# A change to a kernel

A Trainium2 kernel in Tile. Each change is traced through the code before it is run; then its result is given, and at the end why.

## The inputs

From the reference program:

~~~python
D_MODEL = 1024
BATCH = 1
SEQ = 256
DEPTH = 2
CONV_WIDTH = 512
CONV_A_K = 3
N_HEADS = 8
HEAD_DIM = 64
ATTN_WIDTH = N_HEADS * HEAD_DIM
ROT_DIM = HEAD_DIM // 4
ROPE_THETA = 500000.0
MOBA_BLOCK = 256
MOBA_TOPK = 3
Q_CHUNK = 64
LRU_WIDTH = 512
LRU_BLOCKS = 8
LRU_BLOCK_DIM = LRU_WIDTH // LRU_BLOCKS
CONV_C_K = 4
LRU_C = 8.0
N_BRANCHES = 3
IN_COLS = 3 * CONV_WIDTH + 3 * ATTN_WIDTH + 2 * LRU_WIDTH + N_BRANCHES * D_MODEL
D_FF = 2816
N_EXPERTS = 8
TOP_K = 2
EXPERT_FF = 3584
EPS = 1e-6
NEG = -1e30
kernel_name = "hybrid_gated_conv_moba_rglru_moe"
_drawn_inputs = setup_inputs
def setup_inputs(seed: int = 0) -> dict:
    key = jax.random.key(seed)
    ks = iter(jax.random.split(key, 32))
    L = DEPTH
    n_dense = (DEPTH + 1) // 2
    n_moe = DEPTH // 2
    def nrm(shape, fan_in):
        return jax.random.normal(next(ks), shape, jnp.float32) * (fan_in ** -0.5)
    def gain(shape):
        return 1.0 + 0.02 * jax.random.normal(next(ks), shape, jnp.float32)
    def bias(shape):
        return 0.02 * jax.random.normal(next(ks), shape, jnp.float32)
    a0 = jax.random.uniform(next(ks), (L, LRU_WIDTH), jnp.float32, 0.9, 0.999)
    return {
        "x": jax.random.normal(next(ks), (BATCH, SEQ, D_MODEL), jnp.float32),
        "norm_mix": gain((L, D_MODEL)),
        "w_in": nrm((L, D_MODEL, IN_COLS), D_MODEL),
        "conv_a_w": nrm((L, CONV_A_K, CONV_WIDTH), CONV_A_K),
        "wo_a": nrm((L, CONV_WIDTH, D_MODEL), CONV_WIDTH),
        "q_norm": gain((L, HEAD_DIM)),
        "k_norm": gain((L, HEAD_DIM)),
        "wo_b": nrm((L, ATTN_WIDTH, D_MODEL), ATTN_WIDTH),
        "conv_c_w": nrm((L, CONV_C_K, LRU_WIDTH), CONV_C_K),
        "conv_c_b": bias((L, LRU_WIDTH)),
        "rg_w_r": nrm((L, LRU_BLOCKS, LRU_BLOCK_DIM, LRU_BLOCK_DIM), LRU_BLOCK_DIM),
        "rg_b_r": bias((L, LRU_WIDTH)),
        "rg_w_i": nrm((L, LRU_BLOCKS, LRU_BLOCK_DIM, LRU_BLOCK_DIM), LRU_BLOCK_DIM),
        "rg_b_i": bias((L, LRU_WIDTH)),
        "rg_lambda": jnp.log(a0 / (1.0 - a0)),
        "wo_c": nrm((L, LRU_WIDTH, D_MODEL), LRU_WIDTH),
        "w_o": nrm((L, D_MODEL, D_MODEL), D_MODEL),
        "norm_ffn": gain((L, D_MODEL)),
        "ffn_w_gate": nrm((n_dense, D_MODEL, D_FF), D_MODEL),
        "ffn_w_up": nrm((n_dense, D_MODEL, D_FF), D_MODEL),
        "ffn_w_down": nrm((n_dense, D_FF, D_MODEL), D_FF),
        "moe_router": nrm((n_moe, D_MODEL, N_EXPERTS), D_MODEL),
        "moe_w_gate": nrm((n_moe, N_EXPERTS, D_MODEL, EXPERT_FF), D_MODEL),
        "moe_w_up": nrm((n_moe, N_EXPERTS, D_MODEL, EXPERT_FF), D_MODEL),
        "moe_w_down": nrm((n_moe, N_EXPERTS, EXPERT_FF, D_MODEL), EXPERT_FF),
    }
def setup_inputs(seed=0):
    import zlib
    import numpy as np
    out = dict(_drawn_inputs(seed))
    spreads = {}
    factors = {'q_norm': 4.356, 'k_norm': 6.474, 'rg_b_r': 8.0, 'rg_b_i': 6.767}
    for name, (base, spread) in spreads.items():
        noise = np.random.default_rng([zlib.crc32(name.encode()), seed]).standard_normal(out[name].shape)
        drawn = base * np.exp(spread * noise) if base else spread * noise
        out[name] = __import__('jax').numpy.asarray(drawn.astype(out[name].dtype))
    for name, factor in factors.items():
        out[name] = (out[name] * factor).astype(out[name].dtype)
    return out
~~~

## The kernel

This version passes the check below.

~~~python
from collections import deque
import numpy as np
import concourse.bass as bass
import concourse.tile as tile
from concourse import mybir
from concourse._compat import with_exitstack
F32 = mybir.dt.float32
FR = mybir.dt.float32r
I32 = mybir.dt.int32
AF = mybir.ActivationFunctionType
OP = mybir.AluOpType
AX = mybir.AxisListType
PSUM = bass.MemoryType.PSUM
P = 128
D = 1024
KT = 8
S = 256
L = 2
NH = 8
NE = 8
F1 = 2816
FT1 = F1 // P
F2 = 3584
NC2 = F2 // 512
EPS = 1e-6
CAP = 128
RAWS = 6
AHEAD = 2
RATE = 1.25
MRATE = 0.34
TURN = 5
K_ID, K_SUT, K_IOTA, K_MASK = 0, 128, 256, 384
K_COS = 640
K_SIN = 896
K_HSEL = 1152
K_TRI = 1154
K_N = 1218
Q_NM = 0
Q_NF = 16
Q_CA = 32
Q_CC = 56
Q_CB = 88
Q_BR = 96
Q_BI = 104
Q_LAM = 112
Q_QK = 120
Q_RT = 128
Q_N = 192
SWAP = list(range(8, 16)) + list(range(8)) + list(range(16, 32))
XA, BA, CA, QQ, KK, VV, XC, GC, GATE = range(9)
def _b(ap, pos, shape):
    return ap.unsqueeze(pos).to_broadcast(shape)
@with_exitstack
def trunk(ctx, tc, xt, cst, par, rgw, w_in, w_br, w_o, f_gu, f_d, m_g, m_u, m_d, out):
    nc = tc.nc
    dve, act, pe = nc.vector, nc.scalar, nc.tensor
    const = ctx.enter_context(tc.tile_pool(name="const", bufs=1))
    state = ctx.enter_context(tc.tile_pool(name="state", bufs=1))
    raws = ctx.enter_context(tc.tile_pool(name="raws", bufs=6))
    parts = ctx.enter_context(tc.tile_pool(name="parts", bufs=3))
    acts = ctx.enter_context(tc.tile_pool(name="acts", bufs=2))
    xs = [state.tile([P, 4, S], F32, tag=f"x{i}", name=f"x{i}") for i in range(2)]
    def xk(k):
        return xs[k // 4][:, k % 4]
    def x2(k):
        return xs[k // 4][:, k % 4:k % 4 + 2]
    par_t = const.tile([P, Q_N], F32, name="par_t")
    cst_t = const.tile([P, K_N], F32, name="cst_t")
    ones = const.tile([P, P], F32, name="ones")
    nc.gpsimd.memset(ones, 1.0)
    act.dma_start(par_t, par)
    for j in range(4):
        nc.sync.dma_start(x2(2 * j), xt[:, 2 * j:2 * j + 2])
    ident = cst_t[:, K_ID:K_ID + P]
    sut = cst_t[:, K_SUT:K_SUT + P]
    iota = cst_t[:, K_IOTA:K_IOTA + P]
    mask = cst_t[:, K_MASK:K_MASK + 256]
    cosT = cst_t[:, K_COS:K_COS + 256]
    sinT = cst_t[:, K_SIN:K_SIN + 256]
    hsel = cst_t[:, K_HSEL:K_HSEL + 2]
    tri = cst_t[:, K_TRI:K_TRI + 64].rearrange("p (a b) -> p a b", a=8)
    router = par_t[:, Q_RT:Q_RT + 64].rearrange("p (k e) -> p k e", k=KT)
    eps_t = const.tile([P, 1], F32, name="eps_t")
    dve.memset(eps_t, EPS)
    act.activation(const.tile([P, 1], F32, name="warm"), eps_t, AF.Square)
    sp2 = const.tile([P, 8], F32, name="sp2")
    sp4 = const.tile([P, 8], F32, name="sp4")
    hb = const.tile([P, 16], F32, name="hb")
    def softplus_consts():
        lam = par_t[:, Q_LAM:Q_LAM + 8]
        dve.tensor_scalar(hb, par_t[:, Q_BR:Q_BR + 16], 0.5, None, OP.mult)
        t = [const.tile([P, 8], F32, name=f"spt{i}") for i in range(5)]
        a, e, s, q, w = t
        dve.tensor_scalar(a, lam, -1.0, None, OP.mult)
        dve.tensor_tensor(a, a, lam, OP.max)
        act.activation(e, a, AF.Exp, scale=-1.0)
        dve.tensor_scalar(s, e, 2.0, None, OP.add)
        dve.reciprocal(s, s)
        dve.tensor_tensor(s, s, e, OP.mult)
        dve.tensor_tensor(q, s, s, OP.mult)
        dve.memset(w, 1.0 / 15)
        for n in (13, 11, 9, 7, 5, 3, 1):
            dve.tensor_tensor(w, w, q, OP.mult)
            dve.tensor_scalar(w, w, 1.0 / n, None, OP.add)
        dve.tensor_tensor(w, w, s, OP.mult)
        dve.tensor_scalar(a, lam, -1.0, 0.0, OP.mult, OP.max)
        dve.tensor_scalar(w, w, 2.0, None, OP.mult)
        dve.tensor_tensor(w, w, a, OP.add)
        dve.tensor_scalar(sp2, w, -2.0, None, OP.mult)
        dve.tensor_scalar(sp4, w, -4.0, None, OP.mult)
    U, H = 1024, 2048
    def load(raw, src, o, n, pieces=1):
        n = min(n - o, H)
        step = n // pieces
        for i in range(0, n, step):
            nc.sync.dma_start(raw[:, i:i + step], src[:, o + i:o + i + step])
        return raw
    def unit():
        return raws.tile([P, H], F32, tag="raw", name="raw")
    def tiles(src, n, new=unit, pieces=1):
        st = {}
        def get(i):
            o = i * U
            if o % H == 0:
                st["raw"] = load(new(), src, o, n, pieces)
            return split(st["raw"], o % H, min(U, n - o))
        return get
    def split(raw, o, n):
        hi = parts.tile([P, U], FR, tag="whi", name="whi")
        lo = parts.tile([P, U], FR, tag="wlo", name="wlo")
        r = raw[:, o:o + n]
        act.copy(hi[:, :n], r)
        dve.tensor_tensor(lo[:, :n], r, hi[:, :n].bitcast(F32), OP.subtract)
        return hi, lo
    def mm3(ps, wh, wl, at, xh, xl, first, last):
        n = len(xh)
        for k in range(n):
            w = wh[:, (at + k) * P:(at + k + 1) * P]
            pe.matmul(ps, w, xh[k], start=first and k == 0, stop=False)
            pe.matmul(ps, w, xl[k], start=False, stop=False)
        for k in range(n):
            pe.matmul(ps, wl[:, (at + k) * P:(at + k + 1) * P], xh[k], start=False, stop=last and k == n - 1)
    def split_act(hi, lo, src, scale=None):
        if scale is None:
            act.copy(hi, src)
            dve.tensor_tensor(lo, src, hi.bitcast(F32), OP.subtract)
        else:
            act.activation(hi, src, AF.Copy, scale=scale)
            dve.scalar_tensor_tensor(lo, src, scale, hi.bitcast(F32), OP.mult, OP.subtract)
    def two(shape, name):
        t = acts.tile([P, 2] + shape[1:], FR, tag="hx", name=name)
        return t[:, 0], t[:, 1]
    psums = []
    def bank(tag, bufs, name):
        return psums[-1].tile([P, 512], F32, tag=tag, bufs=bufs, name=name)
    def bank2(tag, bufs, name):
        return bank(tag, bufs, name).rearrange("p (a b) -> p a b", a=2)
    class Flow:
        def __init__(self):
            self.ahead = deque()
            self.queue = deque()
            self.lag = []
            self.rate, self.due = 1.0, 0.0
        def push(self, *fs):
            self.queue.extend(fs)
        def soon(self, *fs):
            self.lag.extend(fs)
        def settle(self):
            while self.lag:
                lag, self.lag = self.lag, []
                for f in lag:
                    f()
        def flush(self, n=None):
            while self.queue and (n is None or n > 0):
                self.queue.popleft()()
                n = None if n is None else n - 1
        def until(self, mark):
            while mark not in done:
                self.queue.popleft()()
        def step(self, prep, mm):
            self.ahead.append((prep(), mm))
            if len(self.ahead) > AHEAD:
                self.run()
        def run(self):
            w, mm = self.ahead.popleft()
            lag, self.lag = self.lag, []
            mm(w)
            for f in lag:
                f()
            self.due = min(self.due + self.rate, 3.0)
            self.flush(int(self.due))
            self.due -= int(self.due)
        def end(self):
            while self.ahead:
                self.run()
    flow = Flow()
    done = set()
    def blocks(src, nk, xs, evac, pieces=1, single=False):
        st = {}
        get = tiles(src, nk * 512, pieces=pieces)
        def mm(i):
            def f(w):
                xh, xl = ([x[:, k] for k in range(nk)] if not isinstance(x, list) else x for x in xs())
                hi, lo = w
                n = U // (nk * P)
                for b in range(n):
                    blk_ = i * n + b
                    if blk_ % 2 == 0 or single:
                        st["ps"] = bank2("mm", 3, "ps_mm")
                    mm3(st["ps"][:, blk_ % 2], hi, lo, b * nk, xh, xl, True, True)
                    if single:
                        evac(blk_, st["ps"][:, blk_ % 2])
                    elif blk_ % 2 == 1:
                        evac(blk_ // 2, st["ps"])
            return f
        for i in range(nk * 512 // U):
            flow.step(lambda i=i: get(i), mm(i))
    class Norm:
        def __init__(self, col):
            self.g = par_t[:, col:col + KT]
            self.xh, self.xl = two([P, KT, S], "xg")
            self.ps = bank("sm", 3, "ps_st")
        def pair(self, j):
            self.split(j)
            self.square(j)
            if j == 3:
                flow.soon(self.sums, self.finish)
        def split(self, j):
            for k in (2 * j, 2 * j + 1):
                split_act(self.xh[:, k], self.xl[:, k], xk(k), self.g[:, k:k + 1])
        def square(self, j):
            sq = acts.tile([P, 2, S], F32, tag="sq", bufs=2, name="sq")
            act.activation(sq, x2(2 * j), AF.Square)
            if j == 0:
                self.sq = sq
            else:
                dve.tensor_tensor(self.sq, self.sq, sq, OP.add)
        def sums(self):
            for b in range(2):
                pe.matmul(self.ps[:, :S], ones, self.sq[:, b], start=b == 0, stop=b == 1)
        def finish(self):
            rstd = acts.tile([P, S], F32, tag="rstd", name="rstd")
            act.activation(rstd, self.ps[:, :S], AF.Sqrt, bias=eps_t, scale=1.0 / D)
            dve.reciprocal(rstd, rstd)
            self.rstd, self._rb = rstd, _b(rstd, 1, [P, 2, S])
        @property
        def rb(self):
            return self._rb
        def raw_parts(self):
            return self.xh, self.xl
        def parts(self):
            return self.hh, self.hl
        def normed(self):
            def one(j):
                def f():
                    if j == 0:
                        self.hh, self.hl = two([P, KT, S], "xn")
                    t = acts.tile([P, 2, S], F32, tag="sq", bufs=2, name="xr")
                    dve.tensor_tensor(t, x2(2 * j), self.rb, OP.mult)
                    for b in range(2):
                        k = 2 * j + b
                        split_act(self.hh[:, k], self.hl[:, k], t[:, b], self.g[:, k:k + 1])
                return f
            return [one(j) for j in range(4)]
    class Norms:
        def __init__(self, col):
            self.col = col
        def pair(self, j):
            if j == 0:
                self.norm = Norm(self.col)
            self.norm.pair(j)
    def mixer(l, norm, mp):
        def t2(name, bufs=2, dt=F32):
            return mp.tile([P, 2, S], dt, tag=name, bufs=bufs, name=name)
        rg_t = mp.tile([P, 2, 4, P], F32, tag="rg", name="rg")
        flow.push(lambda: nc.sync.dma_start(rg_t, rgw[l]))
        late, lateA = [], []
        xcp = mp.tile([P, 4, S + 3], F32, tag="xcp", name="xcp")
        nc.gpsimd.memset(xcp[:, :, 0:3], 0.0)
        xcv = [t2("xcv") for _ in range(2)]
        gl = [t2("gl") for _ in range(2)]
        ccw = par_t[:, Q_CC + 16 * l:Q_CC + 16 * l + 16].rearrange("p (k b) -> p k b", k=4)
        ccb = par_t[:, Q_CB + 4 * l:Q_CB + 4 * l + 4]
        def ev_xc(j, ps):
            act.copy(xcp[:, 2 * j:2 * j + 2, 3:S + 3], ps)
            def conv():
                for b in range(2):
                    f = 2 * j + b
                    o = xcv[j][:, b]
                    act.activation(o, xcp[:, f, 3:S + 3], AF.Identity, bias=ccb[:, f:f + 1], scale=ccw[:, 3, f:f + 1])
                    for k in range(3):
                        dve.scalar_tensor_tensor(o, xcp[:, f, k:k + S], ccw[:, k, f:f + 1], o, OP.mult, OP.add)
            late.append(conv)
        def ev_gc(j, ps):
            g = gl[j]
            act.copy(g, ps)
            def gelu():
                w = t2("gt", 3)
                act.activation(w, g, AF.Square, scale=0.044715 ** 0.5)
                dve.scalar_tensor_tensor(w, w, 1.0, g, OP.add, OP.mult)
                act.activation(w, w, AF.Tanh, scale=0.7978845608028654)
                dve.scalar_tensor_tensor(g, w, 1.0, g, OP.add, OP.mult)
            late.append(gelu)
        co = {}
        def recur(j):
            st = {}
            def gates():
                z = [bank2("sm", 3, "ps_z") for _ in range(2)]
                tr, ti = t2("l1", 1), t2("l2", 1)
                for i, t in ((0, tr), (1, ti)):
                    for b in range(2):
                        pe.matmul(z[i][:, b], rg_t[:, i, 2 * j + b], xcv[j][:, b], start=True, stop=True)
                    for b in range(2):
                        c = 8 * i + 4 * l + 2 * j + b
                        act.activation(t[:, b], z[i][:, b], AF.Tanh, bias=hb[:, c:c + 1], scale=0.5)
                st.update(tr=tr, ti=ti)
            def decay():
                tr, ti = st["tr"], st["ti"]
                a, w = t2("l3", 1), t2("l4", 1)
                for b in range(2):
                    f = 4 * l + 2 * j + b
                    act.activation(a[:, b], tr[:, b], AF.Exp, bias=sp4[:, f:f + 1], scale=sp4[:, f:f + 1])
                    act.activation(tr[:, b], tr[:, b], AF.Tanh, bias=sp2[:, f:f + 1], scale=sp2[:, f:f + 1])
                dve.scalar_tensor_tensor(w, a, 1.0, tr, OP.add, OP.mult)
                dve.tensor_scalar(w, w, 0.0, None, OP.min)
                dve.tensor_scalar(a, w, 1.0, None, OP.add)
                dve.scalar_tensor_tensor(w, a, 1.0, w, OP.add, OP.mult)
                dve.scalar_tensor_tensor(ti, ti, 1.0, xcv[j], OP.add, OP.mult)
                act.activation(w, w, AF.Sqrt, scale=-1.0)
                st.update(a=a, w=w)
            def scan():
                a, w, ti, tr = st["a"], st["w"], st["ti"], st["tr"]
                dve.tensor_tensor(ti, ti, w, OP.mult)
                for b in range(2):
                    dve.tensor_tensor_scan(tr[:, b], a[:, b], ti[:, b], 0.0, op0=OP.mult, op1=OP.add)
                dve.scalar_tensor_tensor(ti, gl[j], 0.25, tr, OP.mult, OP.mult)
                if j == 0:
                    co["h"] = mp.tile([P, 4, S], FR, tag="brh", bufs=2, name="ch")
                    co["l"] = mp.tile([P, 4, S], FR, tag="brl", bufs=2, name="cl")
                split_act(co["h"][:, 2 * j:2 * j + 2], co["l"][:, 2 * j:2 * j + 2], ti)
                if j == 1:
                    done.add(f"c{l}")
            return [gates, decay, scan]
        cv = {}
        qk = [[None] * 2 for _ in range(2)]
        ps_st = bank("at", 2, "ps_q")
        ps_s = ps_st[:, 0:32].rearrange("p (i t h) -> p i t h", i=2, t=2)
        def ev_qk(i):
            gain = par_t[:, Q_QK + 4 * l + 2 * i:Q_QK + 4 * l + 2 * i + 2]
            def ev(j, ps):
                sh = t2("gt", 3)
                sq = t2("gt", 3)
                r = mp.tile([P, 2, S], F32, tag=f"qk{i}{j}", name=f"qk{i}{j}")
                act.activation(sq, ps, AF.Square)
                dve.stream_shuffle(sh, ps, SWAP)
                dve.scalar_tensor_tensor(r, ps, gain[:, 0:1], _b(cosT, 1, [P, 2, S]), OP.mult, OP.mult)
                def sums():
                    for b in range(2):
                        for tt in range(2):
                            f = 2 * j + b
                            pe.matmul(ps_s[:, i, tt, 2 * f:2 * f + 2], sq[:, b, tt * P:tt * P + P], hsel, start=True, stop=True)
                flow.soon(sums)
                dve.scalar_tensor_tensor(sh, sh, gain[:, 1:2], _b(sinT, 1, [P, 2, S]), OP.mult, OP.mult)
                dve.tensor_tensor(r, r, sh, OP.add)
                qk[i][j] = r
            return ev
        rqk = mp.tile([P, 2, 2, 8], F32, tag="rqk", name="rqk")
        rq = rqk[:, 0]
        def qk_stats():
            act.activation(rqk, ps_s, AF.Sqrt, bias=eps_t)
            dve.reciprocal(rqk, rqk)
            kx = mp.tile([P, 2, 8, 64], F32, tag="xcp", name="kx")
            for t in range(2):
                act.copy(kx[:, t], _b(rqk[:, 1, t], 2, [P, 8, 64]))
            cv["kx"] = kx
        def k_scale(j):
            def f():
                pk = bank2("sm", 3, "ps_k")
                for b in range(2):
                    f_ = 2 * j + b
                    for t in range(2):
                        w = cv["kx"][:, t, 2 * f_:2 * f_ + 2].rearrange("p h d -> p (h d)")
                        pe.matmul(pk[:, b, t * P:t * P + P], w, ident, start=True, stop=True)
                dve.tensor_tensor(qk[1][j], qk[1][j], pk, OP.mult)
            return f
        v = mp.tile([P, 2, 512], F32, tag="v", name="v")
        def values():
            st = {}
            get = tiles(w_in[l, VV], 4096)
            def mm(i):
                def f(w):
                    hi, lo = w
                    if i == 0:
                        st["ps"] = [bank("mm", 3, "ps_v") for _ in range(2)]
                    hh, hl = norm.raw_parts()
                    for t in range(2):
                        ts = slice(t * P, t * P + P)
                        for xs, w in ((hh, hi), (hl, hi), (hh, lo)):
                            for k in (2 * i, 2 * i + 1):
                                o = (k % 2) * 512
                                pe.matmul(st["ps"][t], xs[:, k, ts], w[:, o:o + 512], start=k == 0 and w is hi and xs is hh,
                                          stop=k == KT - 1 and w is lo)
                    if i == 3:
                        ps, rt = bank("sm", 3, "ps_t"), mp.tile([P, 2], F32, tag="rt", name="rt")
                        for t in range(2):
                            pe.matmul(ps[:, t:t + 1], norm.rstd[:, t * P:t * P + P], ident[:, 0:1], start=True, stop=True)
                        dve.tensor_copy(rt, ps[:, 0:2])
                        for t in range(2):
                            act.activation(v[:, t], st["ps"][t], AF.Copy, scale=rt[:, t:t + 1])
                return f
            for i in range(4):
                flow.step(lambda i=i: get(i), mm(i))
        def ev_xa(j, ps):
            if j == 0:
                cv["xa"] = [t2("xa") for _ in range(2)]
                cv["ua"] = mp.tile([P, 4, S + 2], F32, tag="ua", name="ua")
                nc.gpsimd.memset(cv["ua"][:, :, 0:2], 0.0)
                cv["ah"] = mp.tile([P, 4, S], FR, tag="brh", bufs=2, name="ah")
                cv["al"] = mp.tile([P, 4, S], FR, tag="brl", bufs=2, name="al")
            dve.tensor_tensor(cv["xa"][j], ps, norm.rb, OP.mult)
        caw = par_t[:, Q_CA + 12 * l:Q_CA + 12 * l + 12].rearrange("p (k b) -> p k b", k=3)
        def ev_ca(j, ps):
            ua, xa = cv["ua"], cv["xa"]
            dve.tensor_tensor(ua[:, 2 * j:2 * j + 2, 2:S + 2], xa[j], ps, OP.mult)
            def conv():
                for b in range(2):
                    f = 2 * j + b
                    o = xa[j][:, b]
                    act.activation(o, ua[:, f, 2:S + 2], AF.Copy, scale=caw[:, 2, f:f + 1])
                    for k in range(2):
                        dve.scalar_tensor_tensor(o, ua[:, f, k:k + S], caw[:, k, f:f + 1], o, OP.mult, OP.add)
            def out():
                dve.tensor_tensor(xa[j], xa[j], cv["ba", j], OP.mult)
                split_act(cv["ah"][:, 2 * j:2 * j + 2], cv["al"][:, 2 * j:2 * j + 2], xa[j])
                if j == 1:
                    done.add(f"a{l}")
            lateA.extend([conv, out])
        def ev_ba(j, ps):
            cv["ba", j] = t2(f"l{j + 1}", 1)
            dve.tensor_tensor(cv["ba", j], ps, norm.rb, OP.mult)
        bo = {}
        def pair(f):
            hv = [slice(64 * i, 64 * i + 64) for i in range(2)]
            spans = ((0, slice(0, 128)), (1, slice(128, 384)))
            st = {}
            def scores():
                pss = [bank("at", 2, "ps_s") for _ in range(2)]
                q, k = qk[0][f // 2][:, f % 2], qk[1][f // 2][:, f % 2]
                for i, ps in enumerate(pss):
                    pe.matmul(ps[:, 0:128], q[hv[i], 0:128], k[hv[i], 0:128], start=True, stop=True)
                for i, ps in enumerate(pss):
                    pe.matmul(ps[:, 128:384], q[hv[i], 128:256], k[hv[i]], start=True, stop=True)
                st["sm"] = []
                for i, ps in enumerate(pss):
                    h = 2 * f + i
                    sm = mp.tile([P, 384], F32, tag="sm", bufs=4, name="sm")
                    mx = mp.tile([P, 6], F32, tag="mx", bufs=4, name="mx")
                    for t, sl in spans:
                        dve.tensor_tensor_reduce(sm[:, sl], ps[:, sl], mask[:, 128:256] if t == 0 else mask, rq[:, t, h:h + 1], -3e38,
                                                 OP.add, OP.max, mx[:, t:t + 1])
                    dve.tensor_scalar(mx[:, 0:2], mx[:, 0:2], -0.125, None, OP.mult)
                    for t, sl in spans:
                        act.activation(sm[:, sl], sm[:, sl], AF.Exp, bias=mx[:, t:t + 1], scale=0.125,
                                       accum_out=mx[:, 2 + t:3 + t])
                    dve.reciprocal(mx[:, 4:6], mx[:, 2:4])
                    for t, sl in spans:
                        act.activation(sm[:, sl], sm[:, sl], AF.Copy, scale=mx[:, 4 + t:5 + t])
                    st["sm"].append(sm)
            def turn():
                st["pT"] = []
                for sm in st["sm"]:
                    pt = bank("sm", 3, "ps_pt")
                    for i in range(3):
                        pe.transpose(pt[:, i * P:i * P + P], sm[:, i * P:i * P + P], ident)
                    pT = mp.tile([P, 384], F32, tag="pT", bufs=2, name="pT")
                    act.copy(pT, pt[:, 0:384])
                    st["pT"].append(pT)
            def values():
                po = bank("sm", 3, "ps_o")
                hs = [slice((2 * f + i) * 64, (2 * f + i) * 64 + 64) for i in range(2)]
                for i, pT in enumerate(st["pT"]):
                    pe.matmul(po[hv[i], 0:256], v[:, 0, hs[i]], pT[:, 0:256], start=True, stop=False)
                for i, pT in enumerate(st["pT"]):
                    pe.matmul(po[hv[i], 128:256], v[:, 1, hs[i]], pT[:, 256:384], start=False, stop=True)
                if f == 0:
                    bo["h"] = mp.tile([P, 4, S], FR, tag="brh", bufs=2, name="bh")
                    bo["l"] = mp.tile([P, 4, S], FR, tag="brl", bufs=2, name="bl")
                split_act(bo["h"][:, f], bo["l"][:, f], po[:, 0:256])
                if f == 3:
                    done.add(f"b{l}")
            return scores, turn, values
        mg = mp.tile([P, KT, S], F32, tag="mg", name="mg")
        mo = {}
        def branch(i, n, ys, mark=None):
            sig = {}
            for hf in range(2):
                def ev_g(j, ps):
                    t = t2("gt", 3)
                    act.activation(t, ps, AF.Tanh, scale=0.5)
                    sig[j] = t
                def ev_y(j, ps, hf=hf):
                    q = 4 * hf + 2 * j
                    m = mg[:, q:q + 2]
                    if n == 0:
                        dve.scalar_tensor_tensor(m, sig[j], 1.0, ps, OP.add, OP.mult)
                    else:
                        dve.scalar_tensor_tensor(sig[j], sig[j], 1.0, ps, OP.add, OP.mult)
                        dve.tensor_tensor(m, m, sig[j], OP.add)
                    if n == 2:
                        if q == 0:
                            mo["h"], mo["l"] = two([P, KT, S], "mo")
                        split_act(mo["h"][:, q:q + 2], mo["l"][:, q:q + 2], m, 0.5)
                blocks(w_in[l, GATE + 2 * i + hf], KT, norm.parts, ev_g)
                if mark is not None:
                    flow.until(mark)
                blocks(w_br[l, i, hf], 4, ys, ev_y)
        flow.push(*norm.normed())
        blocks(w_in[l, XA], KT, norm.raw_parts, ev_xa, pieces=2 if l == 0 else 1)
        values()
        flow.push(*norm.normed())
        blocks(w_in[l, BA], KT, norm.raw_parts, ev_ba)
        blocks(w_in[l, QQ], KT, norm.parts, ev_qk(0))
        if l == 0:
            flow.push(softplus_consts)
        blocks(w_in[l, KK], KT, norm.parts, ev_qk(1))
        blocks(w_in[l, CA], KT, norm.parts, ev_ca)
        flow.push(qk_stats, k_scale(0), k_scale(1))
        hs = [pair(f) for f in range(4)]
        flow.push(hs[0][0], hs[1][0])
        flow.rate = RATE
        blocks(w_in[l, XC], KT, norm.parts, ev_xc)
        flow.push(*lateA)
        blocks(w_in[l, GC], KT, norm.parts, ev_gc)
        lq = deque([lambda i=i: late[i]() for i in range(4)] + recur(0) + recur(1))
        for f in range(4):
            flow.push(hs[f][1], lq.popleft(), hs[f][2])
            if f < 2:
                flow.push(hs[f + 2][0])
            flow.push(lq.popleft())
        flow.push(*lq)
        branch(0, 0, lambda: (cv["ah"], cv["al"]), f"a{l}")
        branch(1, 1, lambda: (bo["h"], bo["l"]), f"b{l}")
        flow.rate = 1.0
        branch(2, 2, lambda: (co["h"], co["l"]), f"c{l}")
        flow.end()
        return lambda: (mo["h"], mo["l"])
    def mix_out(l, ms, after, end=True):
        for hf in range(2):
            def ev_o(j, ps, hf=hf):
                q = 4 * hf + 2 * j
                dve.tensor_tensor(x2(q), x2(q), ps, OP.add)
                after(q // 2)
            def ev_1(b, ps, hf=hf):
                k = 4 * hf + b
                dve.tensor_tensor(xk(k), xk(k), ps, OP.add)
                if b % 2 == 1:
                    after(k // 2)
            blocks(w_o[l, hf], KT, ms, ev_o if end else ev_1, single=not end)
        if end:
            flow.end()
    def ffn(norm, after, fp):
        th = fp.tile([P, FT1, S], FR, name="th")
        tl = fp.tile([P, FT1, S], FR, name="tl")
        flow.push(*norm.normed())
        hold = {}
        def ev(c, late):
            def f(j, ps):
                if j == 0:
                    s = fp.tile([P, 2, S], F32, tag="s", bufs=2, name="s")
                    if not late:
                        dve.tensor_tensor(s, ps, norm.rb, OP.mult)
                        act.activation(s, s, AF.Silu)
                    else:
                        act.activation(s, ps, AF.Silu)
                    hold["s"] = s
                else:
                    s = hold["s"]
                    if not late:
                        dve.tensor_tensor(s, s, norm.rb, OP.mult)
                    dve.tensor_tensor(s, s, ps, OP.mult)
                    split_act(th[:, 2 * c:2 * c + 2], tl[:, 2 * c:2 * c + 2], s)
            return f
        for c in range(F1 // 256):
            late = c > 1
            blocks(f_gu[c], KT, norm.parts if late else norm.raw_parts, ev(c, late))
        for m in range(KT):
            st = {}
            get = tiles(f_d[m], FT1 * P)
            def mm(i, m=m, st=st):
                def f(w):
                    hi, lo = w
                    if i == 0:
                        st["ps"] = bank("mm", 3, "ps_d")
                    o, n = 8 * i, min(8, FT1 - 8 * i)
                    mm3(st["ps"][:, :S], hi, lo, 0, [th[:, o + k] for k in range(n)], [tl[:, o + k] for k in range(n)],
                        i == 0, i == 2)
                    if i == 2:
                        dve.tensor_tensor(xk(m), xk(m), st["ps"][:, :S], OP.add)
                        if m % 2 == 1:
                            after(m // 2)
                return f
            for i in range(3):
                flow.step(lambda i=i, get=get: get(i), mm(i))
        flow.end()
    class Moe:
        def __init__(self, ep):
            self.ep = ep
            self.n_raw = 0
            self.x = self.more = None
            self.g = par_t[:, Q_NF + 8:Q_NF + 16]
        def tile(self, shape, name, dt=F32, bufs=1, tag=None):
            return self.ep.tile(shape, dt, tag=tag or name, bufs=bufs, name=name)
        def pair(self, j):
            if j == 0:
                self.acc = self.tile([P, 2, D], "acc")
                self.h2h, self.h2l = two([P, 2, D], "h2")
                self.ps_l = [bank("sm", 3, "ps_l") for _ in range(2)]
                self.ps_v = [bank(t, b, "ps_v") for t, b in (("sm", 3), ("at", 2))]
                self.exact = acts.tile([P, 2, P], FR, tag="rstd", name="exact")
                act.copy(self.exact[:, 0], sut)
                act.copy(self.exact[:, 1], ones)
                self.gr = self.tile([P, KT, 8], "gr")
                dve.tensor_tensor(self.gr, router, _b(self.g, 2, [P, KT, 8]), OP.mult)
            sq = acts.tile([P, 2, S], F32, tag="sq", bufs=2, name="sq")
            if j == 2:
                self.warm = self.tile([P, 1], "warm")
                act.activation(self.warm, eps_t, AF.Sqrt)
            act.activation(sq, x2(2 * j), AF.Square)
            def sums():
                for t in range(2):
                    for k in (2 * j, 2 * j + 1):
                        pe.matmul(self.ps_l[t][:, 0:8], xk(k)[:, t * P:t * P + P], self.gr[:, k], start=k == 0, stop=k == KT - 1)
                if j == 3:
                    self.logits()
            def squares():
                for t in range(2):
                    for k in (2 * j, 2 * j + 1):
                        pe.matmul(self.ps_v[t][:, 0:1], sq[:, k % 2, t * P:t * P + P], ones[:, 0:1], start=k == 0, stop=k == KT - 1)
            def turn():
                ps = bank2(*(("mm", 3) if j < 3 else ("sm", 3)), "ps_tr")
                for t in range(2):
                    for b in range(2):
                        pe.transpose(ps[:, t, b * P:b * P + P], xk(2 * j + b)[:, t * P:t * P + P], ident)
                c = slice(256 * j, 256 * j + 256)
                act.copy(self.h2h[:, :, c], ps)
                act.copy(self.acc[:, :, c], ps)
                def low():
                    dve.tensor_tensor(self.h2l[:, :, c], self.acc[:, :, c], self.h2h[:, :, c].bitcast(F32), OP.subtract)
                if j < 3:
                    low()
                else:
                    self.low = low
            flow.soon(sums, squares, turn)
        def logits(self):
            self.lg = self.tile([P, 2, 8], "lg")
            for t in range(2):
                dve.tensor_copy(self.lg[:, t], self.ps_l[t][:, 0:8])
        def route(self):
            T = self.tile
            lg, self.rt = self.lg, T([P, 2], "rt")
            for t in range(2):
                act.activation(self.rt[:, t:t + 1], self.ps_v[t][:, 0:1], AF.Sqrt, bias=eps_t, scale=1.0 / D)
            act.activation(self.warm, self.rt[:, 0:1], AF.Silu)
            sq, sel = acts.tile([P, 2, S], F32, tag="sq", bufs=2, name="gt"), T([P, 2, 8], "sel", FR)
            gt, eq = (sq[:, i, 0:128].rearrange("p (t a b) -> p t a b", t=2, a=8) for i in range(2))
            la, lb = _b(lg, 2, [P, 2, 8, 8]), _b(lg, 3, [P, 2, 8, 8])
            dve.tensor_tensor(gt, la, lb, OP.is_gt)
            dve.tensor_tensor(eq, la, lb, OP.is_equal)
            dve.tensor_tensor(eq, eq, _b(tri, 1, [P, 2, 8, 8]), OP.mult)
            dve.tensor_tensor(gt, gt, eq, OP.add)
            cnt = T([P, 2, 8], "cnt")
            dve.tensor_reduce(cnt, gt, AX.X, OP.add)
            dve.tensor_scalar(sel, cnt, 1.5, None, OP.is_lt)
            ps_r = bank("sm", 3, "ps_r")
            pe.matmul(ps_r[:, 0:16], self.exact[:, 0], sel.rearrange("p t e -> p (t e)"), start=True, stop=False)
            pe.matmul(ps_r[:, 8:16], self.exact[:, 1], sel[:, 0], start=False, stop=True)
            self.rk = T([P, 2, 8], "rk")
            dve.scalar_tensor_tensor(self.rk, ps_r[:, 0:16].rearrange("p (t e) -> p t e", t=2), 1.0, sel.bitcast(F32), OP.add, OP.mult)
            self.oh0 = self.places(0, self.rk)
            self.low()
            self.sel = sel.bitcast(F32)
        def weigh(self):
            T = self.tile
            lg, sel, rt = self.lg, self.sel, self.rt
            dve.reciprocal(rt, rt)
            ps_n, cmax = bank("sm", 2, "ps_n"), T([P, 1], "cmax")
            pe.matmul(ps_n[:, 0:8], ones, sel[:, 0], start=True, stop=False)
            pe.matmul(ps_n[:, 0:8], ones, sel[:, 1], start=False, stop=True)
            dve.tensor_reduce(cmax, ps_n[:, 0:8], AX.X, OP.max)
            self.cint = T([P, 1], "cint", I32)
            dve.tensor_copy(self.cint, cmax)
            cf, m1 = T([P, 2, 8], "cf"), T([P, 2], "m1")
            dve.tensor_tensor(lg, lg, _b(rt, 2, [P, 2, 8]), OP.mult)
            dve.tensor_reduce(m1, lg, AX.X, OP.max)
            dve.tensor_tensor(cf, lg, _b(m1, 2, [P, 2, 8]), OP.subtract)
            act.activation(cf, cf, AF.Tanh, scale=0.5)
            den = T([P, 2, 8], "den")
            dve.tensor_scalar(den, cf, -1.0, 1.0, OP.mult, OP.add)
            dve.reciprocal(den, den)
            dve.scalar_tensor_tensor(cf, cf, 1.0, den, OP.add, OP.mult)
            dve.tensor_tensor(cf, cf, sel, OP.mult)
            dve.tensor_reduce(m1, cf, AX.X, OP.add)
            dve.reciprocal(m1, m1)
            self.rc = T([P, 2, 8, 2], "rc")
            dve.tensor_copy(self.rc[:, :, :, 0], _b(rt, 2, [P, 2, 8]))
            dve.tensor_tensor(self.rc[:, :, :, 1], cf, _b(m1, 2, [P, 2, 8]), OP.mult)
        def places(self, p, rk):
            oh = self.tile([P, 2, 2, P], "oh", FR)
            shape = [P, 2, 2, P]
            dve.tensor_tensor(oh, iota.unsqueeze(1).unsqueeze(1).to_broadcast(shape), _b(rk[:, :, 2 * p:2 * p + 2], 3, shape), OP.is_equal)
            return oh
        def gather(self, p, oh, tag, bufs):
            if self.x is None:
                self.x = self.tile([P, 2, 3, KT, P], "x_e", FR)
            x = self.x[:, :, 0:2] if p % 2 == 0 else self.x[:, :, 0:3:2]
            fs, hold = [], {}
            for f in range(KT + 1):
                def one(f=f):
                    if f:
                        evac(f - 1)
                    if f < KT:
                        hold[f] = bank2(tag, bufs, "ps_x")[:, 0]
                        for i, src in enumerate((self.h2h, self.h2l)):
                            for t in range(2):
                                pe.matmul(hold[f], src[:, t, f * P:f * P + P], oh[:, t].rearrange("p e s -> p (e s)"),
                                          start=i + t == 0, stop=i + t == 2)
                fs.append(one)
            def evac(f):
                ps = hold[f].rearrange("p (e s) -> p e s", e=2)
                split_act(x[:, 0, :, f], x[:, 1, :, f], ps, self.g[:, f:f + 1])
            return x, fs
        def slots(self, p, oh):
            ps = bank("sm", 2, "ps_rs")
            for e in range(2):
                for t in range(2):
                    pe.matmul(ps[:, 2 * e:2 * e + 2], oh[:, t, e].bitcast(F32), self.rc[:, t, 2 * p + e], start=t == 0, stop=t == 1)
            rs = self.tile([P, 2, 2], "rs", bufs=2)
            dve.tensor_copy(rs, ps[:, 0:4].rearrange("p (e i) -> p e i", e=2))
            return rs
        def back(self, e, oh):
            ps = bank("sm", 2, "ps_c")
            for t in range(2):
                pe.transpose(ps[:, t * P:t * P + P], oh[:, t, e % 2].bitcast(F32), ident)
            ct = acts.tile([P, S], FR, tag="rstd", name="ct")
            act.copy(ct, ps[:, 0:S])
            return ct
        def unit(self):
            r = self.n_raw % (8 + RAWS)
            self.n_raw += 1
            if 2 <= r < 2 + RAWS:
                return self.ep.tile([P, H], F32, tag="raw", bufs=RAWS, name="raw")
            if r < 6 + RAWS:
                return unit()
            if self.more is None:
                self.more = acts.tile([P, 2, H], F32, tag="hx", name="more")
            return self.more[:, r - 6 - RAWS]
        def experts(self, rk, first):
            st = {}
            rk = rk or (lambda: self.rk)
            def gate_up(e, c, i, later=False):
                src = (m_g, m_u)[i]
                hold = {}
                get = tiles(src[e, c], 4096, self.unit)
                def mm(n):
                    def f(w):
                        hi, lo = w
                        x = st["x", e // 2][:, :, e % 2]
                        if n == 0:
                            hold["ps"] = bank("gu", 4, "ps_gu")
                        ps = hold["ps"]
                        for i_, w in ((0, hi), (1, hi), (0, lo)):
                            for k in (2 * n, 2 * n + 1):
                                o = (k % 2) * 512
                                pe.matmul(ps, x[:, i_, k], w[:, o:o + 512], start=k == 0 and w is hi and i_ == 0,
                                          stop=k == KT - 1 and w is lo)
                        if n == 3:
                            rs = st["rs", e // 2][:, e % 2, 0:1]
                            if i == 0:
                                s = acts.tile([P, 512], F32, tag="sq", bufs=2, name="s")
                                act.activation(s, ps, AF.Silu, scale=rs)
                                st["s", e, c] = s
                            else:
                                s = st["s", e, c]
                                dve.scalar_tensor_tensor(s, ps, rs, s, OP.mult, OP.mult)
                    return f
                fs = [lambda n=n: flow.step(lambda: get(n), mm(n)) for n in range(4)]
                if later:
                    return fs
                for f in fs:
                    f()
            def turn(e, c):
                s = st["s", e, c]
                ps = bank("sm", 2, "ps_tt")
                for i in range(4):
                    pe.transpose(ps[:, i * P:i * P + P], s[:, i * P:i * P + P], ident)
                if (e, c) == seq[-1]:
                    t = raws.tile([P, 2, 512], FR, tag="raw", name="t")
                else:
                    t = state.tile([P, 2, 512], FR, tag="x1", name="t")
                split_act(t[:, 0], t[:, 1], ps)
                st["t", e, c] = t
            def down(e, c):
                get = tiles(m_d[e, c], 4096, self.unit, 2 if (e, c) == seq[-1] else 1)
                def mm(n):
                    def f(w):
                        hi, lo = w
                        if c == 0 and n == 0:
                            st["y", e] = [bank("y", 2, "ps_y") for _ in range(2)]
                        t, q = st["t", e, c], n // 2
                        y = st["y", e][q]
                        a, z = c == 0 and n % 2 == 0, c == NC2 - 1 and n % 2 == 1
                        for i, w in ((0, hi), (1, hi), (0, lo)):
                            for b in range(2):
                                k = 2 * (n % 2) + b
                                pe.matmul(y, t[:, i, k * P:k * P + P], w[:, b * 512:b * 512 + 512],
                                          start=a and w is hi and i + b == 0, stop=z and w is lo and b == 1)
                        if z:
                            end = (e, c) == seq[-1]
                            pool, tag = (raws, "raw") if end and q else (state, "x0")
                            ys = pool.tile([P, 2, 512], FR, tag=tag, name="y")
                            split_act(ys[:, 0], ys[:, 1], y, st["rs", e // 2][:, e % 2, 1:2])
                            fs = [combine(e, ys, q, t) for t in range(2)]
                            if end and q == 0:
                                fs = [lambda fs=fs: flow.soon(*fs)]
                            flow.soon(*fs)
                    return f
                for n in range(4):
                    flow.step(lambda n=n: get(n), mm(n))
            def combine(e, ys, q, t):
                def f():
                    ps = bank(*(("gu", 4) if e == NE - 1 else ("sm", 2)), "ps_cb")
                    for i in range(2):
                        pe.matmul(ps, st["ct", e][:, t * P:t * P + P], ys[:, i], start=i == 0, stop=i == 1)
                    c = slice(q * 512, q * 512 + 512)
                    a = self.acc[:, t, c]
                    dve.tensor_tensor(a, a, ps, OP.add)
                    if e == NE - 1:
                        nc.sync.dma_start(out[t * P:t * P + P, c], a)
                return f
            def begin(p, oh=None, tag="sm", bufs=2):
                def f():
                    o = self.places(p, rk()) if oh is None else oh
                    st["x", p], fs = self.gather(p, o, tag, bufs)
                    flow.queue.extendleft(reversed(fs + [lambda: st.update({("rs", p): self.slots(p, o), ("oh", p): o})]))
                return f
            flow.rate = 1.0
            seq = [(e, c) for e in range(NE) for c in range(NC2)]
            def start():
                if first:
                    begin(0, self.oh0, "gu", 4)()
                    flow.flush(KT + 1)
                    flow.queue.extendleft((lambda: None, self.weigh))
                else:
                    begin(0)()
                    flow.flush()
            def rest():
                for n, (e, c) in enumerate(seq):
                    todo = (gate_up(e, c, 0, True) if n else head[AHEAD:]) + gate_up(e, c, 1, True)
                    for i, f in enumerate(todo):
                        f()
                        if n and i == TURN:
                            turn(*seq[n - 1])
                    if n:
                        down(*seq[n - 1])
                    else:
                        flow.rate = MRATE
                    if c == 2:
                        flow.push(lambda e=e: st.update({("ct", e): self.back(e, st["oh", e // 2])}))
                    if c == 3 and e % 2 == 1 and e + 1 < NE:
                        flow.push(begin(e // 2 + 1))
                turn(*seq[-1])
                down(*seq[-1])
                flow.end()
                flow.settle()
                flow.flush()
            head = gate_up(0, 0, 0, True)
            for i in range(AHEAD):
                head[i]()
            return start, rest
    PE, DVE, ACT = mybir.EngineType.PE, mybir.EngineType.DVE, mybir.EngineType.Activation
    with tc.tile_pool(name="psA", bufs=1, space=PSUM) as ps:
        psums.append(ps)
        norm = Norm(Q_NM)
        for j in range(4):
            norm.split(j)
        flow.soon(*[lambda j=j: norm.square(j) for j in range(4)], norm.sums, norm.finish)
        flow.push(lambda: nc.sync.dma_start(cst_t, cst))
        with tc.tile_pool(name="mix0", bufs=1) as pool:
            ms = mixer(0, norm, pool)
        nxt = Norms(Q_NF)
        mix_out(0, ms, nxt.pair)
        norm = nxt.norm
        nxt = Norms(Q_NM + 8)
        with tc.manual_schedule(engines={PE}), tc.tile_pool(name="ffn", bufs=1) as pool:
            ffn(norm, nxt.pair, pool)
        with tc.tile_pool(name="mix1", bufs=1) as pool:
            ms = mixer(1, nxt.norm, pool)
        ep = ctx.enter_context(tc.tile_pool(name="moe", bufs=1))
        m = Moe(ep)
        mix_out(1, ms, m.pair, False)
        start, rest = m.experts(None, True)
        flow.settle()
        flow.flush()
        m.route()
    with tc.tile_pool(name="psB", bufs=1, space=PSUM) as ps:
        psums.append(ps)
        start()
        with tc.manual_schedule(engines={PE, DVE, ACT}):
            rest()
        rk2 = m.tile([P, 2, 8], "rk2")
        dve.tensor_scalar(rk2, m.rk, float(-CAP), None, OP.add)
        most = nc.values_load(m.cint[0:1, 0:1], min_val=0, max_val=S)
        with tc.If(most > CAP):
            start, rest = m.experts(lambda: rk2, False)
            start()
            rest()
def _consts():
    c = np.zeros((P, K_N), np.float32)
    p = np.arange(P)
    c[:, K_ID:K_ID + P] = np.eye(P)
    d = p % 64
    c[:, K_SUT:K_SUT + P] = p[:, None] < p[None, :]
    c[:, K_IOTA:K_IOTA + P] = p[None, :] + 1
    c[:, K_MASK + P:K_MASK + 2 * P] = np.where(p[None, :] <= p[:, None], 0.0, -1e30)
    inv = np.float32(500000.0) ** (-np.arange(0, 16, 2, dtype=np.float32) / np.float32(16))
    ang = np.arange(S, dtype=np.float32)[None, :] * inv.astype(np.float32)[:, None]
    cos, sin = np.cos(ang), np.sin(ang)
    c[:, K_COS:K_COS + S] = 1.0
    for m in range(P):
        if d[m] < 16:
            c[m, K_COS:K_COS + S] = cos[d[m] % 8]
            c[m, K_SIN:K_SIN + S] = sin[d[m] % 8] * (-1.0 if d[m] < 8 else 1.0)
    c[:, K_HSEL] = (p < 64) / 64.0
    c[:, K_HSEL + 1] = (p >= 64) / 64.0
    e = np.arange(8)
    c[:, K_TRI:K_TRI + 64] = (e[None, :] < e[:, None]).reshape(1, 64)
    return c
def _feat(a, n):
    a = np.asarray(a)
    a = a.reshape(a.shape[:-1] + (n, P))
    return np.moveaxis(a, -1, 0).reshape(P, -1)
def _layout(i):
    i = {k: np.asarray(v) for k, v in i.items()}
    d = np.arange(64)
    partner = np.where(d < 8, d + 8, np.where(d < 16, d - 8, d))
    qk = []
    for l in range(L):
        for g in (i["q_norm"][l], i["k_norm"][l]):
            qk += [np.tile(g, 2), np.tile(g[partner], 2)]
    par = np.concatenate([
        _feat(i["norm_mix"], 8), _feat(i["norm_ffn"], 8), _feat(i["conv_a_w"], 4), _feat(i["conv_c_w"], 4),
        _feat(i["conv_c_b"], 4), _feat(i["rg_b_r"], 4), _feat(i["rg_b_i"], 4), _feat(i["rg_lambda"], 4),
        np.stack(qk, 1), i["moe_router"][0].reshape(KT, P, NE).transpose(1, 0, 2).reshape(P, 64)], 1)
    rg = np.zeros((L, P, 2, 4, P), np.float32)
    for n, w in enumerate((i["rg_w_r"], i["rg_w_i"])):
        for b in range(8):
            o = 64 * (b % 2)
            rg[:, o:o + 64, n, b // 2, o:o + 64] = w[:, b]
    def cols(w, width):
        k, n = w.shape[-2:]
        w = w.reshape(w.shape[:-2] + (k // P, P, n // width, width))
        m = w.ndim
        return w.transpose(tuple(range(m - 4)) + (m - 2, m - 3, m - 4, m - 1))
    def fixed(w):
        c = cols(w, P)
        s = c.shape
        c = c.reshape(s[:-4] + (s[-4] // 4, 4) + s[-3:])
        c = np.moveaxis(c, -4, -3)
        return c.reshape(c.shape[:-3] + (-1,))
    w_in = fixed(i["w_in"]).copy()
    w_in[:, VV] = cols(i["w_in"], 512)[:, VV].reshape(L, P, 4096)
    w_br = np.stack([fixed(i[n]) for n in ("wo_a", "wo_b", "wo_c")], 1)
    w_o = fixed(i["w_o"])
    g, u = (cols(i[n][0], P).reshape(F1 // 256, 2, P, 1024) for n in ("ffn_w_gate", "ffn_w_up"))
    f_gu = np.concatenate([g, u], 1).transpose(0, 2, 1, 3).reshape(F1 // 256, P, 4096)
    f_d = cols(i["ffn_w_down"][0], P).reshape(KT, P, FT1 * P)
    m_g, m_u = (cols(i[n][0], 512).reshape(NE, NC2, P, 4096) for n in ("moe_w_gate", "moe_w_up"))
    m_d = i["moe_w_down"][0].reshape(NE, NC2, 4, P, 2, 512).transpose(0, 1, 3, 4, 2, 5).reshape(NE, NC2, P, 4096)
    xt = i["x"][0].T.reshape(KT, P, S).transpose(1, 0, 2)
    a = dict(xt=xt, cst=_consts(), par=par, rgw=rg, w_in=w_in, w_br=w_br, w_o=w_o, f_gu=f_gu, f_d=f_d, m_g=m_g, m_u=m_u, m_d=m_d)
    return {k: np.ascontiguousarray(v) for k, v in a.items()}
def kernel(**inputs):
    import concourse.bacc as bacc
    from concourse.bass_utils import run_bass_kernel_spmd
    arrays = {f"in_{k}": v for k, v in _layout(inputs).items()}
    nc = bacc.Bacc("TRN2", target_bir_lowering=False, num_devices=1)
    args = [nc.dram_tensor(k, a.shape, mybir.dt.from_np(a.dtype), kind="ExternalInput").ap() for k, a in arrays.items()]
    args.append(nc.dram_tensor("out_0_dram", (S, D), F32, kind="ExternalOutput").ap())
    with tile.TileContext(nc) as tc:
        trunk(tc, *args)
    r = run_bass_kernel_spmd(nc, [arrays], core_ids=[0])
    return r.results[0]["out_0_dram"].reshape(1, S, D)
~~~

## The check

Each version is built for the chip and then run in the instruction-level simulator with its race detector on. The run must end, and the outputs must be finite and agree with the reference within bounds. A version can fail by a data race, a semaphore race, a deadlock, NaN or inf, wrong values, a read of memory that it has not written, or a refusal by the build. The simulator fills memory that was never written with NaN and refuses most reads of bytes that still belong to an earlier tile. Tile gives a tile its slot at its first write; tiles of one tag take their slots in the order in which the code first writes them, while other ready work may be reordered; a deadlock over slots is found when the kernel is built.

## Change 1, to the kernel above

~~~diff
--- before.py
+++ after.py
@@ -275,13 +275,16 @@
         rg_t = mp.tile([P, 2, 4, P], F32, tag="rg", name="rg")
         flow.push(lambda: nc.sync.dma_start(rg_t, rgw[l]))
         late, lateA = [], []
-        xcp = mp.tile([P, 4, S + 3], F32, tag="xcp", name="xcp")
-        nc.gpsimd.memset(xcp[:, :, 0:3], 0.0)
+        xc = {}
         xcv = [t2("xcv") for _ in range(2)]
         gl = [t2("gl") for _ in range(2)]
         ccw = par_t[:, Q_CC + 16 * l:Q_CC + 16 * l + 16].rearrange("p (k b) -> p k b", k=4)
         ccb = par_t[:, Q_CB + 4 * l:Q_CB + 4 * l + 4]
         def ev_xc(j, ps):
+            if j == 0:
+                xc["p"] = mp.tile([P, 4, S + 3], F32, tag="xcp", name="xcp")
+                nc.gpsimd.memset(xc["p"][:, :, 0:3], 0.0)
+            xcp = xc["p"]
             act.copy(xcp[:, 2 * j:2 * j + 2, 3:S + 3], ps)
             def conv():
                 for b in range(2):
@@ -885,7 +888,7 @@
             norm.split(j)
         flow.soon(*[lambda j=j: norm.square(j) for j in range(4)], norm.sums, norm.finish)
         flow.push(lambda: nc.sync.dma_start(cst_t, cst))
-        with tc.tile_pool(name="mix0", bufs=1) as pool:
+        with tc.manual_schedule(engines={PE}), tc.tile_pool(name="mix0", bufs=1) as pool:
             ms = mixer(0, norm, pool)
         nxt = Norms(Q_NF)
         mix_out(0, ms, nxt.pair)
@@ -893,7 +896,7 @@
         nxt = Norms(Q_NM + 8)
         with tc.manual_schedule(engines={PE}), tc.tile_pool(name="ffn", bufs=1) as pool:
             ffn(norm, nxt.pair, pool)
-        with tc.tile_pool(name="mix1", bufs=1) as pool:
+        with tc.manual_schedule(engines={PE}), tc.tile_pool(name="mix1", bufs=1) as pool:
             ms = mixer(1, nxt.norm, pool)
         ep = ctx.enter_context(tc.tile_pool(name="moe", bufs=1))
         m = Moe(ep)
~~~

### Trace

1. Hunks in order.
 - Hunk 1: `xcp` (tag "xcp", bufs=1, 4*259*4 = 4144 B) is no longer created and memset at mixer start. It is created in `ev_xc` at `j == 0`, with its gpsimd memset of columns 0:3. Tag "xcp" is shared with `kx` (2*8*64*4 = 4096 B).
 - Hunks 2 and 3: mixer 0 and mixer 1 run under `tc.manual_schedule(engines={PE})`, so PE keeps code order.

2. Who writes the bytes of `xcp` before `conv` reads them? The memset covers columns 0:3 of all four f. `act.copy(xcp[:, 2 * j:2 * j + 2, 3:S + 3], ps)` covers 3:259. `conv` reads `k:k + S` for k=0..2 plus 3:259, so 0..258. The closure takes the local `xcp = xc["p"]`, which is the same tile for j=0 and j=1. All bytes are written first.

3. Does the slot order of tag "xcp" still work, with `kx` and `xcp` on one slot? The queue is needed.
 - Layer 0 holds cst, rg and 4 `normed`. XA makes 2 runs and `values` makes 4, which pops all 6.
 - The second `normed` set goes in BA's 4 runs, and `softplus_consts` goes in KK.
 - The queue is then empty at `flow.push(qk_stats, k_scale(0), k_scale(1))`; two score closures follow and the rate becomes 1.25.
 - XC step 0 runs CA block 2, due 1.25, pops `qk_stats`.
 - Step 1 runs CA block 3, due 1.5, pops `k_scale(0)`.
 - Step 2 runs XC block 0, due 1.75, pops `k_scale(1)`.
 - Step 3 runs XC block 1, whose evac is `ev_xc(0)`.
 So `kx` has its last reader traced before the first write of `xcp`. The memset waits only for PE work already behind it.

4. Is layer 1 the same? Runs at 1.25 in layer 0 are XC 4, GC 4, branches 0 and 1 with 12 each: 32 * 1.25 = 40, residue 0. Layer 1 starts with rg plus 4 `normed`, popped within 6 runs, so its XC phase repeats step 3. `sums` and `finish` wait in `lag` and run before the first flush.

5. With PE in code order, does any other tag need a release traced later? The tail queue is T0, conv0, V0, S2, conv1, T1, gelu0, V1, S3, gelu1, T2, gates0, V2, decay0, T3, scan0, V3, gates1, decay1, scan1.
 - "sm" in SBUF, bufs 4: scores 0 and 1 fill it, and T0 frees two before S2, T1 before S3.
 - "pT", bufs 2: each V precedes the next T.
 - "gt", bufs 3: two live `sig` tiles and one local gelu tile. In `ev_qk`, `sq` is read by `sums` one run later, before the next evac.
 - "l1"/"l2": `ba` is last read in `out` of `lateA`, all popped during GC, before `gates`.
 Each of these is free in code order.

6. Tags "brh"/"brl", bufs 2, hold ah, bh, ch. Is `ch` written while `ah` still has readers? GC leaves due at 0. Branch 0 pops 5, 2, 5, then 3 closures (V2, then decay0 and T3). Branch 1's first step runs branch 0's hf=1 step 0 of `w_br` and then pops scan0. The last reader of `ah`, hf=1 step 1, is traced after it. So `split_act(co["h"]...)` waits for that matmul. Does the matmul need anything behind the wait? Its weights were split in an earlier `prep`, its bank comes from "mm", and no PE instruction of scan0 or later lies before it. gates1, whose `ti` needs slot "l2", is traced two runs later. The wait ends and no cycle forms.

7. PSUM: mm 3 + sm 3 + at 2 = 8 banks. `ps_v` holds two mm banks while the third is free. `ps_q` in "at" is last read in `qk_stats`, before `scores` takes both. The "sm" banks are opened and read inside single closures.

8. Tag "hx", bufs 2: the first `xn` is fully written (popped by the end of `values`) before the second is started. `mo` takes the slot of `xg`, last read by BA. "whi"/"wlo", bufs 3, fit AHEAD=2.

9. Bank hazards under PE order: `scores` puts its two 64-row tiles in separate banks `pss[0]` and `pss[1]`. `po` uses different quadrants in one bank, so the two `start=True` clear different regions; the Trainium skill's PSUM page makes the zero region bank times quadrants. Both starts precede both accumulates.

10. Operands: a gpsimd memset of SBUF is legal, and the tag's size remains 4144 B. The `manual_schedule` form is the one around `ffn`.

11. Weighing: the riskiest access is the late memset of `xcp` on the slot of `kx`. It is closed by `k_scale(1)` being popped one run before `ev_xc(0)`. Next is `ch` waiting for `ah`, closed by the independent matmul that follows. No fault is found; a pass is expected.

Verdict before the run: it passes the check (chance of passing: 90 in 100).

### Result

The version passed the check. It also gave the right result on a Trainium2 chip.

## Why change 1 passed

A near version deadlocked:

~~~text
DeadlockException: Deadlock detected!
Tile kx_941 (needed by I-942, InstTensorCopy from kernel.py::374) is waiting for a slot of tag 'xcp' of pool 'mix0' (bufs=1); all of that tag's slots are held by xcp_115.
Tile whi_1016 (needed by I-1018, InstTensorCopy from kernel.py::132) is waiting for a slot of tag 'whi' (without tag= or offset=, a tile's tag is its name) of pool 'parts' (bufs=3); all of that tag's slots are held by whi_910, whi_944, whi_981.
[cut]
~~~

From that version to this one:

~~~diff
--- before.py
+++ after.py
@@ -276,6 +276,5 @@
         flow.push(lambda: nc.sync.dma_start(rg_t, rgw[l]))
         late, lateA = [], []
-        xcp = mp.tile([P, 4, S + 3], F32, tag="xcp", name="xcp")
-        nc.gpsimd.memset(xcp[:, :, 0:3], 0.0)
+        xc = {}
         xcv = [t2("xcv") for _ in range(2)]
         gl = [t2("gl") for _ in range(2)]
@@ -283,4 +282,8 @@
         ccb = par_t[:, Q_CB + 4 * l:Q_CB + 4 * l + 4]
         def ev_xc(j, ps):
+            if j == 0:
+                xc["p"] = mp.tile([P, 4, S + 3], F32, tag="xcp", name="xcp")
+                nc.gpsimd.memset(xc["p"][:, :, 0:3], 0.0)
+            xcp = xc["p"]
             act.copy(xcp[:, 2 * j:2 * j + 2, 3:S + 3], ps)
             def conv():
~~~

Most fragile is tag "xcp" (bufs=1), shared by `xcp` and `kx`. This version first writes `xc["p"]` inside `ev_xc` at `j == 0`. Traced order: `qk_stats` (writes `kx`) after CA block 2, `k_scale(0)` after CA block 3, `k_scale(1)` after XC block 0, then `ev_xc(0)` at the end of XC block 1. So every reader of `kx`, all of them `k_scale` matmuls, is traced before the new tile's first write, no matmul ahead of them on the ordered PE queue needs that tile, and `kx` frees its slot.

The near version differs only in the lines that place this tile. Its early `nc.gpsimd.memset(xcp[:, :, 0:3], 0.0)` gave xcp_115 the slot from the start. Its last reader, `conv`, needs the XC matmuls; PE, kept in code order, had the `k_scale` matmuls before them; those read `kx`, and kx_941 waited for xcp_115. The message names this pair. By the code, whi_910, whi_944 and whi_981 are likely the weights of XC blocks 0, 1 and 2, and whi_1016 those of block 3: a consequence, not the cause.

The starting kernel has the same early memset, but PE there was not held to code order, so XC matmuls could likely pass the waiting `k_scale`. The deciding rule comes from the check's text, with the message: a slot is taken at first write, in code order within a tag.

The trace in hindsight. Step 3 decided it, and its count recomputes: 1.25, 1.5 and 1.75 pop one closure each, before XC block 1 evacuates. Steps 4 to 6 also hold: 32 * 1.25 = 40, and branch 0 pops 5, 2, 5, 3. Step 7 is false in "The "sm" banks are opened and read inside single closures": `self.ps = bank("sm", 3, "ps_st")` is made in `Norm.__init__`, written in `sums` and read in `finish`. It is harmless, since the two closures stand together in the lag list. The pass settles the doubts about build-time slot cycles in "brh", "l2" and "hx". The trace did not set out that the early memset would close a cycle under PE order; the near run shows it.

To carry over. When an engine is fixed to code order, check for each bufs=1 tag shared by two tiles that the first tile's last reader is traced before the second's first write, counting an early memset as the first write.
